# Forward pass of a transformer with several attention kinds and feed-forward blocks

A Trainium2 kernel in raw Bass, and a series of changes to it. Each change is traced through the code, then its result is given.

The kernel keeps the residual stream `h` in SBUF and runs norms, several kinds of attention, a gated linear attention and feed-forward blocks over 512 tokens. The sync queue streams weight chunks into two `raw` slots, and `pool` splits each chunk into a rounded part `wh` and a remainder `wl`. `mm3` then adds each K tile of a projection as three matmuls into one of eight PSUM banks. The scalar and vector engines take the banks out, apply activations, masks, softmax and residual adds, and hand tiles back to the tensor engine. Explicit semaphores with running counts, such as `w_loaded`, `w_split`, `w_used` and the groups made by `sems`, order every hand-over between the queues.

## The inputs

The reference program's inputs, by name, type and shape:

~~~text
x: float32 [1, 512, 1024]
attn_norm: float32 [2, 1024]
ffn_norm: float32 [2, 1024]
final_norm: float32 [1024]
e_w_in: float32 [1, 1024, 1952]
e_q_norm: float32 [1, 256]
e_kv_norm: float32 [1, 128]
e_w_uq: float32 [1, 256, 768]
e_w_ukv: float32 [1, 128, 1024]
e_w_out: float32 [1, 1024, 1024]
o_w_qkv: float32 [1, 1024, 1280]
o_sinks: float32 [1, 16]
o_w_out: float32 [1, 1024, 1024]
f_w_gate_up: float32 [2, 1024, 5632]
f_w_down: float32 [2, 2816, 1024]
a_norm_2: float32 [1, 1024]
a_w_in_2: float32 [1, 1024, 3088]
a_w_gate_up_2: float32 [1, 16, 512]
a_b_gate_2: float32 [1, 512]
a_head_norm_2: float32 [1, 256]
a_w_out_2: float32 [1, 1024, 1024]
kv_norm_2: float32 [1024]
w_kv_2: float32 [1024, 2048]
k_norm_2: float32 [64]
b_norm_2: float32 [1, 1024]
b_w_q_2: float32 [1, 1024, 1024]
b_q_norm_2: float32 [1, 64]
b_lambda_2: float32 [1, 4, 64]
b_head_norm_2: float32 [1, 128]
b_w_out_2: float32 [1, 1024, 1024]
mlp_norm_2: float32 [2, 1024]
mlp_w1_2: float32 [2, 1024, 4096]
mlp_w2_2: float32 [2, 4096, 1024]
~~~

## The kernel

This version passes the check below. Parts that the changes do not touch are left out, as marked.

~~~python
from contextlib import ExitStack
import numpy as np
import concourse.bass as bass
from concourse import mybir
F32 = mybir.dt.float32
F32R = mybir.dt.float32r
U32 = mybir.dt.uint32
ACT = mybir.ActivationFunctionType
ALU = mybir.AluOpType
P = 128
TOK = 512
TB = TOK // P
D = 1024
KD = D // P
EPS = 1e-6
FF = 2816
HALF_FF = FF // 2
KF = HALF_FF // P
HID = 4096
HALF_HID = HID // 2
KH = HALF_HID // P
MASKED = -1e30
LAMBDA_INIT = 0.8 - 0.6 * float(np.exp(-0.3))
GLA_TAU = 16.0
SLOT = KD * 256
LEVELS = (64, 32, 16, 8, 4, 2, 1)
GAINS = {}
# ... lines 28 to 33 left out
NGAINS = _at
class Stage:
    def __init__(self, base, iters, body, tail=()):
        self.base, self.iters, self.body, self.tail = base, iters, body, tail
        self.step = len(body)
        self.count = iters * len(body) + len(tail)
        assert iters == 1 or self.step % 2 == 0
def same(base, array, elems, n, first=0):
    if n == 1:
        return Stage(base, 1, [(array, elems, first, 0)])
    tail = [(array, elems, first + n - 1, 0)] if n % 2 else []
    return Stage(base, n // 2, [(array, elems, first, 2), (array, elems, first + 1, 2)], tail)
def turns(eng, iters, body):
    body(0)
    if iters > 1:
        with eng.Fori(1, iters) as i:
            body(i)
def each_chunk(eng, st, fn):
    def body(i):
        for u, entry in enumerate(st.body):
            fn(entry, i, st.base + st.step * i + u, (st.base + u) % 2,
               (st.base + u) // 2 + (st.step // 2) * i + 1 if st.iters > 1 else (st.base + u) // 2 + 1,
               st.step * i + u)
    turns(eng, st.iters, body)
    for u, entry in enumerate(st.tail):
        c = st.base + st.iters * st.step + u
        fn(entry, 0, c, c % 2, c // 2 + 1, c - st.base)
class Mark:
    def __init__(self, sem, base):
        self.sem, self.base = sem, base
def wait_for(eng, mark, value):
    if isinstance(mark, Mark):
        eng.wait_ge(mark.sem, value + mark.base)
    else:
        eng.wait_ge(mark, value)
def wait_past(eng, mark, value):
    if not isinstance(value, int) or value > 0:
        wait_for(eng, mark, value)
def build(nc, dram):
    with ExitStack() as ctx:
        _build(nc, dram, ctx)
def _build(nc, dram, ctx):
    chunks = 0
    ORDER = []
    def stage(make, *args):
        nonlocal chunks
        st = make(chunks, *args)
        ORDER.append(st)
        chunks += st.count
        return st
    W = dram
# ... lines 85 to 111 left out
    def sb(name, shape, dt=F32):
        return ctx.enter_context(nc.sbuf_tensor(name, shape, dt))
    def sem(name):
        return ctx.enter_context(nc.semaphore(name))
# ... lines 116 to 119 left out
    wh = [sb(f"wh{i}", [P, SLOT], F32R) for i in range(2)]
    wl = [sb(f"wl{i}", [P, SLOT], F32R) for i in range(2)]
    sq = sb("sq", [P, 4, TOK])
    rstd = sb("rstd", [P, TOK])
    xf = sb("xf", [P, 2, TOK])
    gains = sb("gains", [P, NGAINS])
    ident = sb("ident", [P, P])
    ones = sb("ones", [P, P])
    blockones = sb("blockones", [P, P])
    eps = sb("eps", [P, 1])
    small = sb("small", [P, 64])
    arena_base = (nc.sbuf_base + 63) // 64 * 64
    def area(name, specs, start=arena_base):
        at, out = start, []
        for n, shape, dt in specs:
            size = int(np.prod(shape[1:])) * 4
            out.append(nc.alloc_sbuf_tensor_at(f"{name}_{n}", list(shape), dt, offset=at))
            at += (size + 63) // 64 * 64
        assert at <= nc.sbuf_usable_end, (name, at, nc.sbuf_usable_end)
        return out, at
    (oh, ol), arena_rest = area("mix", [("oh", (P, KD, TOK), F32R), ("ol", (P, KD, TOK), F32R)])
    (e_cqh, e_cql, e_ckh, e_ckl, e_q0, e_q1, e_k0, e_k1, e_v0, e_v1, e_p, e_t0, e_t1, e_causal, e_ropeq), _ = area("mla", [
         ("cqh", (P, 2, TOK), F32R), ("cql", (P, 2, TOK), F32R),
         ("ckh", (P, 1, TOK), F32R), ("ckl", (P, 1, TOK), F32R),
         ("q0", (P, 2, TOK), F32), ("q1", (P, 2, TOK), F32),
         ("k0", (P, 2, TOK), F32), ("k1", (P, 2, TOK), F32),
         ("v0", (P, TB, P), F32), ("v1", (P, TB, P), F32),
         ("p", (P, 4, TOK), F32), ("t0", (P, TB, TOK), F32), ("t1", (P, TB, TOK), F32),
         ("causal", (P, TOK), F32), ("ropeq", (P, TOK), F32)], arena_rest)
    (d_q0, d_q1, d_k0, d_k1, d_v0, d_v1, d_p, d_t0, d_t1, d_b0, d_b1), _ = area("dil", [
        ("q0", (P, TOK), F32), ("q1", (P, TOK), F32), ("k0", (P, TOK), F32), ("k1", (P, TOK), F32),
        ("v0", (P, TB, P), F32), ("v1", (P, TB, P), F32),
        ("p", (P, 4, TOK), F32), ("t0", (P, TB, TOK), F32), ("t1", (P, TB, TOK), F32),
        ("b0", (P, 2, TOK), F32), ("b1", (P, 2, TOK), F32)], arena_rest)
    (s_q0, s_q1, s_k, s_v, s_p, s_t0, s_t1, s_b0, s_b1, s_neg0, s_neg1, s_es), _ = area("swa", [
        ("q0", (P, TOK), F32), ("q1", (P, TOK), F32), ("k", (P, TOK), F32), ("v", (P, TB, P), F32),
        ("p", (P, 4, TOK), F32), ("t0", (P, TB, TOK), F32), ("t1", (P, TB, TOK), F32),
        ("b0", (P, 2, 256), F32), ("b1", (P, 2, 256), F32), ("neg0", (P, 2), F32),
        ("neg1", (P, 2), F32), ("es", (P, 8), F32)], arena_rest)
    (hidh, hidl), _ = area("ffn", [("hidh", (P, KH, TOK), F32R), ("hidl", (P, KH, TOK), F32R)])
    (g_b, g_z, g_wg, g_q, g_k, g_v, g_g, g_tmp, g_e, g_ks0, g_ks1, g_qs0, g_qs1, g_at, g_qe, g_kt,
     g_ktt, g_s, g_masks, g_reset, g_y, g_cum), _ = area("gla", [
         ("b", (P, 4, TOK), F32), ("z", (16, TOK), F32), ("wg", (16, TOK), F32),
         ("q", (P, TOK), F32), ("k", (P, TOK), F32), ("v", (P, TB, 256), F32),
         ("g", (P, 2, TOK), F32), ("tmp", (P, TOK), F32), ("e", (P, TOK), F32),
         ("ks0", (P, TOK), F32), ("ks1", (P, TOK), F32), ("qs0", (P, TOK), F32),
         ("qs1", (P, TOK), F32), ("at", (P, TOK), F32), ("qe", (P, TOK), F32),
         ("kt", (P, TOK), F32), ("ktt", (P, TOK), F32), ("s", (P, 256), F32),
         ("masks", (P, 8, P), U32), ("reset", (P, TOK), F32), ("y", (P, 2, TOK), F32),
         ("cum", (P, TOK), F32)], arena_rest)
    (f_kh, f_kl, f_o, f_q0, f_q1, f_k0, f_k1, f_v0, f_v1, f_p, f_t, f_causal, f_raw, f_lam), _ = area("diff", [
        ("kh", (P, KD, TOK), F32R), ("kl", (P, KD, TOK), F32R), ("o", (P, KD, TOK), F32),
        ("q0", (P, TOK), F32), ("q1", (P, TOK), F32), ("k0", (P, TOK), F32), ("k1", (P, TOK), F32),
        ("v0", (P, TB, P), F32), ("v1", (P, TB, P), F32), ("p", (P, 8, TOK), F32),
        ("t", (P, TB, TOK), F32), ("causal", (P, TOK), F32), ("raw", (P, 2, TOK), F32),
        ("lam", (P, 260), F32)])
    rsum, rinv, nmax, lamr = small[:, 0:8], small[:, 8:16], small[:, 16:24], small[:, 24:28]
    lam = small[:, 32:40]
    kc_tab, ks_tab = xf[:, 0, :], xf[:, 1, :]
    ps = ctx.enter_context(nc.psum_tensor("ps", [P, 8, TOK], F32))
    A0, A1, T_BANK, O_BANK = 0, 1, 6, 7
    S_BANKS = 2
    w_loaded = [sem("w_loaded0"), sem("w_loaded1")]
    w_rounded = sem("w_rounded")
    w_split = sem("w_split")
    w_used = sem("w_used")
    x_loaded = sem("x_loaded")
    const_loaded = sem("const_loaded")
    consts_made = sem("consts_made")
    out_stored = sem("out_stored")
    def sems(tag, names):
        return {n: sem(f"{tag}_{n}") for n in names.split()}
    block = ctx.enter_context(nc.Block())
    def stand_alone(ins):
        return ins.wait_op(consts_made, 2, "sem-ge")
    def mm3(pe, out, sh, sl, mh, ml, start, stop):
        pe.matmul(out, sh, mh, start=start, stop=False)
        pe.matmul(out, sh, ml, start=False, stop=False)
        return pe.matmul(out, sl, mh, start=False, stop=stop)
    def chunk_w(slot, kt, cols):
        n = kt * cols
        return (wh[slot][:, 0:n].rearrange("p (k n) -> p k n", k=kt),
                wl[slot][:, 0:n].rearrange("p (k n) -> p k n", k=kt))
    norm_sems = sems("norm", "squared summed logged rstd scaled rounded split")
    resid_sems = sems("resid", "added")
    up_sems = sems("up", "acted made rounded split")
    counted = {}
    def marks(group, adds):
        out = {}
        for name, n in adds.items():
            key = (id(group), name)
            out[name] = Mark(group[name], counted.get(key, 0))
            counted[key] = counted.get(key, 0) + n
        return out
    class Norm:
        def __init__(self, nt, src, outs):
            n = nt * max(1, len(outs))
            self.s = marks(norm_sems, dict(squared=nt, summed=nt, logged=1, rstd=1, scaled=n,
                                           rounded=nt * len(outs), split=nt * len(outs)))
            self.nt, self.src = nt, src
            self.outs, self.bank = outs, T_BANK
    def norm_act(act, N, ready):
# ... lines 222 to 224 left out
        for t in range(N.nt):
            if t >= 4:
                wait_for(act, s["summed"], t - 3)
            act.activation(sq[:, t % 4, :], N.src(t), ACT.Square).then_inc(s["squared"].sem, 1)
        wait_for(act, s["summed"], N.nt)
        act.activation(rstd[:, :], ps[:, N.bank, :], ACT.Ln, bias=eps[:, 0:1],
                       scale=1.0 / (N.nt * P)).then_inc(s["logged"].sem, 1)
        wait_for(act, s["logged"], 1)
        act.activation(rstd[:, :], rstd[:, :], ACT.Exp, scale=-0.5).then_inc(s["rstd"].sem, 1)
        m = 0
        for high, _, _ in N.outs:
# ... lines 236 to 239 left out
    def norm_dve(dve, N, ready=()):
# ... lines 241 to 246 left out
        todo = [(hi, lo, g, t) for hi, lo, g in N.outs for t in range(N.nt)]
        def scale(m):
            _, _, g, t = todo[m]
            if m >= 2:
                wait_for(dve, s["split"], m - 1)
            dve.scalar_tensor_tensor(out=xf[:, m % 2, :], in0=N.src(t), scalar=gains[:, g + t:g + t + 1],
                                     in1=rstd[:, :], op0=ALU.mult, op1=ALU.mult).then_inc(s["scaled"].sem, 1)
        scale(0)
        for m, (hi, lo, g, t) in enumerate(todo):
# ... lines 256 to 260 left out
    def norm_pe(pe, N):
        s = N.s
        for t in range(N.nt):
            wait_for(pe, s["squared"], t + 1)
            pe.matmul(ps[:, N.bank, :], ones[:, :], sq[:, t % 4, :], start=(t == 0),
                      stop=(t == N.nt - 1)).then_inc(s["summed"].sem, 1)
    class Resid:
        def __init__(self, st, kt, nt, xs, ready, before=0, prev=None):
            self.st, self.kt, self.nt, self.xs, self.ready = st, kt, nt, xs, ready
            self.added = marks(resid_sems, dict(added=st.count))["added"]
            self.before, self.prev, self.read, self.per = before, prev, self.added, 1
    def banks_read(pe, X, n):
        if isinstance(n, int) and n < 2:
            if X.prev:
                wait_for(pe, X.prev.read, X.prev.per * (X.prev.st.count + n - 1))
        else:
            wait_for(pe, X.read, X.per * (n - 1))
# ... lines 278 to 292 left out
    def resid_dve(dve, R):
        def one(entry, i, c, slot, uses, n):
            par = slot
            dve.wait_ge(w_used, c + 1)
            to = h[:, bass.ds(n * R.nt, R.nt), :] if not isinstance(n, int) else h[:, n * R.nt:(n + 1) * R.nt, :]
            dve.tensor_tensor(to, to, ps[:, 2 * par:2 * par + R.nt, :], ALU.add).then_inc(R.added.sem, 1)
        each_chunk(dve, R.st, one)
    class Up:
        def __init__(self, st, ready, swiglu, prev=None):
            self.st, self.ready, self.swiglu, self.prev = st, ready, swiglu, prev
            n = st.count * (1 if swiglu else 2)
            self.s = marks(up_sems, dict(acted=n, made=n, rounded=n, split=n))
            self.read, self.per = (self.s["made"], 1) if swiglu else (self.s["acted"], 2)
    def at_tile(buf, n):
        return buf[:, n, :] if isinstance(n, int) else buf[:, bass.ds(n, 1), :].rearrange("p a t -> p (a t)")
# ... lines 308 to 321 left out
    def up_act(act, U):
        s = U.s
        def one(entry, i, c, slot, uses, n):
            par = slot
            act.wait_ge(w_used, c + 1)
            if U.swiglu:
                wait_past(act, s["made"], n - 1)
                act.activation(sq[:, par, :], ps[:, 2 * par, :], ACT.Silu).then_inc(s["acted"].sem, 1)
                wait_for(act, s["made"], n + 1)
                act.activation(at_tile(hidh, n), sq[:, 2 + par, :], ACT.Copy).then_inc(s["rounded"].sem, 1)
            else:
                for j in range(2):
                    wait_past(act, s["made"], 2 * n + j - 1)
                    act.activation(sq[:, j, :], ps[:, 2 * par + j, :], ACT.Relu).then_inc(s["acted"].sem, 1)
                for j in range(2):
                    wait_for(act, s["made"], 2 * n + j + 1)
                    act.activation(at_tile(hidh, 2 * n + j), sq[:, 2 + j, :], ACT.Copy).then_inc(s["rounded"].sem, 1)
        each_chunk(act, U.st, one)
    def up_dve(dve, U):
# ... lines 341 to 390 left out
    def latents_dve(dve):
        dve.wait_ge(w_used, st_ein.base + 2)
        dve.wait_ge(rope_loaded, 32)
        for t, tab in enumerate((kc_tab, ks_tab)):
            dve.tensor_tensor(k_rot[64:P, t, :], ps[64:P, 3 + t, :], tab[64:P, :],
                              ALU.mult).then_inc(lat["roped"], 1)
        dve.wait_ge(lat["roped"], 2)
        dve.tensor_tensor(k_rot[64:P, 2, :], k_rot[64:P, 0, :], k_rot[64:P, 1, :],
                          ALU.add).then_inc(lat["roped"], 1)
    rope_loaded = sem("rope_loaded")
    key_placed = sem("key_placed")
    ATT_ALL = ("q_staged k_staged v_staged scored masked exped inverted normed turned pt_copied pv_done "
           "o_rounded o_taken")
    ATT_MORE = {"mla": "", "dil": " tab_loaded0 tab_loaded1", "swa": " tab_loaded0 tab_loaded1 es",
# ... lines 405 to 407 left out
    def attention(tag, kind, st, pairs, scale, q, k, v, p, pt, tab, first_out):
        A = Att()
        A.kind, A.st, A.pairs, A.scale, A.first_out = kind, st, pairs, scale, first_out
        A.q, A.k, A.v, A.p, A.pt, A.tab = q, k, v, p, pt, tab
        A.s = sems(tag, ATT_ALL + ATT_MORE[kind])
        return A
    CAUSAL = [(0, (i + 1) * P) for i in range(TB)]
    BAND = [(max(i - 1, 0) * P, (i + 1) * P) for i in range(TB)]
    def span(A, i):
        return BAND[i] if A.kind == "swa" else CAUSAL[i]
    def heads_q(A, st, hh, i):
        if A.kind == "mla":
            return A.q[st][:, hh, i * P:(i + 1) * P]
        return A.q[st][64 * hh:64 * hh + 64, i * P:(i + 1) * P]
    def heads_k(A, st, hh, i):
        a, b = span(A, i)
        if A.kind == "mla":
            return A.k[st][:, hh, a:b]
        return A.k[st][64 * hh:64 * hh + 64, a:b]
    def table(A, st, hh, i):
        a, b = span(A, i)
        if A.kind in ("mla", "diff"):
            return A.tab[st][:, TOK - (b - a):TOK]
        full = 256 if A.kind == "swa" else TOK
        return A.tab[st][:, hh, full - (b - a):full]
    def attention_steps(eng, A, project, step):
        n = A.pairs
        project(0, 0, 0, 0)
        project(0, 0, 0, 1)
        def body(i):
            for u in range(2):
                step(2 * i + u, u, i, (2 * i + u + 1, 1 - u, i + u))
        turns(eng, n // 2 - 1, body)
        i = n // 2 - 1
        step(n - 2, 0, i, (n - 1, 1, i))
        step(n - 1, 1, i, None)
# ... lines 444 to 534 left out
        def turn_p(p, hh, units):
            for i in range(TB):
                a, b = span(A, i)
                u = units * p + (4 * hh if units == 8 else 0) + i
                pe.wait_ge(s["normed"], u + 1)
                wait_past(pe, s["pt_copied"], u)
                for j in range((b - a) // P):
                    last = pe.transpose(ps[:, T_BANK, j * P:(j + 1) * P],
                                        A.p[:, i, j * P:(j + 1) * P], ident[:, :])
                last.then_inc(s["turned"], 1)
# ... lines 545 to 585 left out
    def att_act(act, A, ready=()):
# ... lines 587 to 589 left out
        def proj(p, st, turn, part):
# ... lines 591 to 617 left out
            else:
                if part == 0:
                    for j in range(2):
                        act.wait_ge(s["raw_staged"], 2 * p + j + 1)
                        act.activation(sq[:, j, :], f_raw[:, j, :], ACT.Square).then_inc(s["squared"], 1)
                else:
                    act.wait_ge(w_used, c + 1)
                    act.activation(A.v[st][:, :, :], ps[:, A0, :].rearrange("p (a b) -> p a b", a=TB),
                                   ACT.Copy).then_inc(s["v_staged"], 1)
                    for j in range(2):
                        act.wait_ge(sums_made, 2 * p + j + 1)
                        wait_past(act, s["k_staged" if j else "q_staged"], p)
                        act.activation(sq[:, 2 + j, :], ps[:, A1 - j, :], ACT.Ln, bias=eps[:, 0:1],
                                       scale=1.0 / 64).then_inc(s["logged"], 1)
                        act.wait_ge(s["logged"], 2 * p + j + 1)
                        act.activation(sq[:, 2 + j, :], sq[:, 2 + j, :], ACT.Exp, scale=-0.5)\
                           .then_inc(s["rooted"], 1)
        def exps(p, hh):
            for i in range(TB):
# ... lines 637 to 639 left out
                slot = (4 * hh if kind == "diff" else 0) + i
                act.wait_ge(s["masked"], u + 1)
                act.activation(A.p[:, slot, 0:b - a], A.p[:, slot, 0:b - a], ACT.Exp, scale=-1.0,
                               bias=nmax[:, row:row + 1], accum_out=rsum[:, row:row + 1])\
# ... lines 644 to 682 left out
    def att_dve(dve, A, ready=()):
# ... lines 684 to 686 left out
        def proj(p, st, turn, part):
            if kind == "swa":
                if part == 0:
                    wait_past(dve, s["masked"], 8 * (p - 1))
                    g = GAINS["sinks"] + 2 * p
                    src = gains[:, g:g + 2] if isinstance(p, int) else gains[:, bass.ds(g, 2)]
                    dve.tensor_scalar(A.neg[st][:, :], src, -1.0, None, ALU.mult).then_inc(sinks_ready, 1)
                return
            c = A.st.base + 2 * p + part
# ... lines 696 to 717 left out
        def mask(p, st, turn, hh):
            for i in range(TB):
                a, b = span(A, i)
                u = 8 * p + 4 * hh + i
                row = 4 * hh + i
                slot = (4 * hh if kind == "diff" else 0) + i
                dve.wait_ge(s["scored"], u + 1)
                if kind in ("dil", "swa") and hh == 0 and i == 0:
                    dve.wait_ge(s[f"tab_loaded{st}"], 16 * (turn + 1))
                    if kind == "swa":
                        dve.wait_ge(sinks_ready, p + 1)
                if kind == "diff":
                    wait_past(dve, s["turned"], 4 * (p - 1) + i + 1)
                    wait_past(dve, s["normed"], 4 * p)
                else:
                    wait_past(dve, s["turned"], u - 3)
                if u_is_late(p, hh):
                    dve.wait_ge(s["exped"], exped_before(A, p, hh))
                start = A.neg[st][:, hh:hh + 1] if kind == "swa" else 3e38
                stand_alone(dve.tensor_tensor_reduce(
                    A.p[:, slot, 0:b - a], ps[:, S_BANKS + i, 0:b - a], table(A, st, hh, i), -A.scale,
                    start, ALU.add, ALU.min, nmax[:, row:row + 1])).then_inc(s["masked"], 1)
            if kind == "swa":
                dve.wait_ge(s["masked"], 8 * p + 4 * hh + 4)
                dve.tensor_scalar(s_es[:, 4 * hh:4 * hh + 4], nmax[:, 4 * hh:4 * hh + 4],
                                  A.neg[st][:, hh:hh + 1], None, ALU.subtract).then_inc(s["es"], 1)
        def u_is_late(p, hh):
            return not (isinstance(p, int) and p == 0)
        def exped_before(A, p, hh):
            per = 10 if A.kind == "swa" else 8
            return per * p + (per // 2) * hh - per // 2
        def norm(p, hh):
            per = 10 if kind == "swa" else 8
            dve.wait_ge(s["exped"], per * p + (per // 2) * (hh + 1))
            r = slice(4 * hh, 4 * hh + 4)
            if kind == "swa":
                dve.tensor_tensor(rsum[:, r], rsum[:, r], s_es[:, r], ALU.add).then_inc(s["es"], 1)
                dve.wait_ge(s["es"], 2 * (2 * p + hh) + 2)
            dve.reciprocal(rinv[:, r], rsum[:, r]).then_inc(s["inverted"], 1)
            dve.wait_ge(s["inverted"], 2 * p + hh + 1)
            for i in range(TB):
                a, b = span(A, i)
                dve.tensor_scalar(A.p[:, i, 0:b - a], A.p[:, i, 0:b - a], rinv[:, 4 * hh + i:4 * hh + i + 1],
                                  None, ALU.mult).then_inc(s["normed"], 1)
        def norm_diff(p):
            dve.wait_ge(s["exped"], 8 * p + 8)
            dve.reciprocal(rinv[:, 0:8], rsum[:, 0:8]).then_inc(s["inverted"], 1)
            dve.wait_ge(s["inverted"], 2 * p + 1)
            dve.tensor_scalar(lamr, rinv[:, 4:8], lam[:, 7:8], None, ALU.mult).then_inc(s["inverted"], 1)
            for i in range(TB):
                a, b = span(A, i)
                dve.tensor_scalar(A.p[:, i, 0:b - a], A.p[:, i, 0:b - a], rinv[:, i:i + 1], None,
                                  ALU.mult).then_inc(p_scaled, 1)
            dve.wait_ge(s["inverted"], 2 * p + 2)
            for i in range(TB):
                a, b = span(A, i)
                dve.wait_ge(p_scaled, 4 * p + i + 1)
                dve.scalar_tensor_tensor(out=A.p[:, i, 0:b - a], in0=A.p[:, 4 + i, 0:b - a],
                                         scalar=lamr[:, i:i + 1], in1=A.p[:, i, 0:b - a],
                                         op0=ALU.mult, op1=ALU.add).then_inc(s["normed"], 1)
        def step(p, st, turn, nx):
            mask(p, st, turn, 0)
# ... lines 780 to 825 left out
    def swa_kv_act(act):
        act.wait_ge(kv_keys, 1)
        act.activation(s_k[:, :], ps[:, A1, :], ACT.Copy).then_inc(kv_taken, 1)
        act.wait_ge(w_used, st_okv.base + 1)
        act.activation(s_v[:, :, :], ps[:, O_BANK, :].rearrange("p (a b) -> p a b", a=TB), ACT.Copy)\
           .then_inc(kv_taken, 1)
    def final_dve(dve):
        wait_for(dve, n_fin.s["rstd"], 1)
        for t in range(KD):
            g = GAINS["final"] + t
            dve.scalar_tensor_tensor(out=h[:, t, :], in0=h[:, t, :], scalar=gains[:, g:g + 1],
                                     in1=rstd[:, :], op0=ALU.mult, op1=ALU.mult)\
               .then_inc(n_fin.s["scaled"].sem, 1)
    G = sems("gla", "tables z_taken pre_made biased absed exped1 logged lowered combined scanned "
             "q_taken k_taken v0_made v_taken g_taken cum_taken diff e ks qs products merged zeroed "
             "eb qe dlast elast kt_made kt_turned ktt_taken upd_made state out_made squared summed "
             "hlogged hrstd hy hy2 rounded split")
    def bview(x, s_):
        return x.rearrange("p (n b) -> p n b", b=2 * s_)
    def gla_gate_pe(pe):
        c = st_z.base
        w_h, w_l = chunk_w(c % 2, KD, P)
        pe.wait_ge(w_split, c + 1)
        for k in range(KD):
            wait_for(pe, n_a.s["split"], k + 1)
            last = mm3(pe, ps[:, 0, :], w_h[:, k, :], w_l[:, k, :], xh[:, k, :], xl[:, k, :],
                       k == 0, k == KD - 1)
        last.then_inc(w_used, 1)
        pe.wait_ge(G["z_taken"], 1)
        pe.wait_ge(G["tables"], 48)
        for hd in range(4):
            pe.matmul(ps[:, 4 + hd, :], g_wg[:, hd * P:(hd + 1) * P], g_z[:, :], start=True, stop=True)\
              .then_inc(G["pre_made"], 1)
    def gla_gate_act(act):
        wait_for(act, n_a.s["rstd"], 1)
        act.dma_start(g_wg[:, :], dram["a_gate_up"]).then_inc(G["tables"], 16)
        act.dma_start(g_masks[:, :, :], dram["level_masks"].rearrange("p (a b) -> p a b", a=8))\
           .then_inc(G["tables"], 16)
        act.dma_start(g_reset[:, :], dram["scan_reset"]).then_inc(G["tables"], 16)
        act.wait_ge(w_used, st_z.base + 1)
        act.activation(g_z[:, :], ps[0:16, 0, :], ACT.Copy).then_inc(G["z_taken"], 1)
        for hd in range(4):
            act.wait_ge(G["pre_made"], hd + 1)
            g = GAINS["b_gate"] + hd
            act.activation(sq[:, hd, :], ps[:, 4 + hd, :], ACT.Identity, bias=gains[:, g:g + 1])\
               .then_inc(G["biased"], 1)
        for hd in range(4):
            act.wait_ge(G["biased"], hd + 1)
            wait_past(act, G["combined"], hd)
            act.activation(g_tmp[:, :], sq[:, hd, :], ACT.Abs).then_inc(G["absed"], 1)
            act.wait_ge(G["absed"], hd + 1)
            act.activation(g_tmp[:, :], g_tmp[:, :], ACT.Exp, scale=-1.0).then_inc(G["exped1"], 1)
            act.wait_ge(G["exped1"], hd + 1)
            act.activation(g_tmp[:, :], g_tmp[:, :], ACT.Ln, bias=1.0).then_inc(G["logged"], 1)
    def gla_gate_dve(dve):
        dve.memset(g_at[:, :], 0.0).then_inc(G["zeroed"], 1)
        for buf in (g_ks0, g_ks1, g_qs0, g_qs1):
            dve.memset(buf[:, :], 0.0).then_inc(G["zeroed"], 1)
        dve.wait_ge(G["tables"], 48)
        for hd in range(4):
            dve.wait_ge(G["logged"], hd + 1)
            dve.scalar_tensor_tensor(out=sq[:, hd, :], in0=sq[:, hd, :], scalar=0.0, in1=g_tmp[:, :],
                                     op0=ALU.min, op1=ALU.subtract).then_inc(G["combined"], 1)
            dve.wait_ge(G["combined"], hd + 1)
            dve.tensor_tensor_scan(g_b[:, hd, :], g_reset[:, :], sq[:, hd, :], 0.0, ALU.mult, ALU.add)\
               .then_inc(G["scanned"], 1)
    NL = len(LEVELS) + 1
    KS, QS = (g_ks0, g_ks1), (g_qs0, g_qs1)
    def gla_pe(pe):
        def body(hd):
# ... lines 896 to 925 left out
            for lv in range(NL):
                n = NL * hd + lv
                kk, qq = (KS[lv % 2], QS[lv % 2]) if lv < NL - 1 else (g_k, g_q)
                if lv < NL - 1:
                    pe.wait_ge(G["ks"], (NL - 1) * hd + lv + 1)
                    pe.wait_ge(G["qs"], (NL - 1) * hd + lv + 1)
                wait_past(pe, G["merged"], n - 1)
                for t in range(TB):
# ... lines 934 to 945 left out
            for t in range(TB):
# ... lines 947 to 956 left out
                if t < TB - 1:
                    pe.matmul(ps[:, 5, 0:256], g_ktt[:, t * P:(t + 1) * P], g_v[:, t, :],
                              start=True, stop=True).then_inc(G["upd_made"], 1)
            for dv in range(2):
                pe.wait_ge(G["squared"], 2 * hd + dv + 1)
# ... lines 962 to 964 left out
    def gla_act(act):
        def body(hd):
# ... lines 967 to 969 left out
            wait_past(act, G["qe"], hd)
            act.activation(g_q[:, :], ps[:, 0, :], ACT.Copy, scale=float(P) ** -0.5).then_inc(G["q_taken"], 1)
            for j in range(2):
                if j == 0:
# ... lines 974 to 984 left out
            for lv, s_ in enumerate(LEVELS):
# ... lines 986 to 989 left out
                d, e = bview(g_tmp[:, :], s_), bview(g_e[:, :], s_)
                act.activation(e[:, :, 0:s_], d[:, :, 0:s_], ACT.Exp, scale=-1.0 / GLA_TAU).then_inc(G["e"], 1)
                act.activation(e[:, :, s_:2 * s_], d[:, :, s_:2 * s_], ACT.Exp, scale=1.0 / GLA_TAU)\
                   .then_inc(G["e"], 1)
            wait_past(act, G["state"], 3 * hd)
            act.wait_ge(G["cum_taken"], hd + 1)
            act.wait_ge(G["qs"], (NL - 1) * (hd + 1))
            act.activation(g_e[:, :], g_cum[:, :], ACT.Exp, scale=1.0 / GLA_TAU).then_inc(G["eb"], 1)
            act.wait_ge(G["dlast"], hd + 1)
            act.activation(g_tmp[:, :], g_tmp[:, :], ACT.Exp, scale=1.0 / GLA_TAU).then_inc(G["elast"], 1)
            act.wait_ge(G["kt_turned"], hd + 1)
            wait_past(act, G["upd_made"], 3 * hd)
# ... lines 1002 to 1009 left out
            act.wait_ge(G["hlogged"], hd + 1)
            act.activation(rstd[:, :], rstd[:, :], ACT.Exp, scale=-0.5).then_inc(G["hrstd"], 1)
            for dv in range(2):
                act.wait_ge(G["hy2"], 2 * hd + dv + 1)
                act.activation(at_tile(oh, 2 * hd + dv), g_y[:, dv, :], ACT.Copy).then_inc(G["rounded"], 1)
        turns(act, 4, body)
    def gla_dve(dve):
        def body(hd):
# ... lines 1018 to 1020 left out
            wait_past(dve, G["products"], NL * hd)
            dve.tensor_copy(g_k[:, :], ps[:, 1, :]).then_inc(G["k_taken"], 1)
            if isinstance(hd, int):
                dve.wait_ge(G["scanned"], 4)
                dve.wait_ge(G["zeroed"], 5)
            wait_past(dve, G["state"], 3 * hd)
            dve.tensor_copy(g_cum[:, :], at_tile(g_b, hd)).then_inc(G["cum_taken"], 1)
            dve.wait_ge(G["cum_taken"], hd + 1)
            dve.wait_ge(G["q_taken"], hd + 1)
            dve.wait_ge(G["k_taken"], hd + 1)
            wait_past(dve, G["out_made"], 4 * hd)
            def merge(lv):
                n = NL * hd + lv
                dve.wait_ge(G["products"], n + 1)
                wait_past(dve, G["merged"], n)
                stand_alone(dve.copy_predicated(
                    g_at[:, :].rearrange("p (a b) -> p a b", a=TB),
                    g_masks[:, lv:lv + 1, :].broadcast_to([P, TB, P]),
                    ps[:, 2 + lv % 2, :].rearrange("p (a b) -> p a b", a=TB)))\
                   .then_inc(G["merged"], 1)
            for lv, s_ in enumerate(LEVELS):
                n = (NL - 1) * hd + lv
                b = bview(g_cum[:, :], s_)
                ref = b[:, :, s_ - 1:s_].broadcast_to([P, TOK // (2 * s_), 2 * s_])
                wait_past(dve, G["e"], 2 * n)
                dve.tensor_tensor(bview(g_tmp[:, :], s_), b, ref, ALU.subtract).then_inc(G["diff"], 1)
                if lv > 0:
                    merge(lv - 1)
                dve.wait_ge(G["e"], 2 * n + 2)
                if lv >= 2:
                    dve.wait_ge(G["products"], NL * hd + lv - 1)
                e = bview(g_e[:, :], s_)
                dve.tensor_tensor(bview(KS[lv % 2][:, :], s_)[:, :, 0:s_], bview(g_k[:, :], s_)[:, :, 0:s_],
                                  e[:, :, 0:s_], ALU.mult).then_inc(G["ks"], 1)
                dve.tensor_tensor(bview(QS[lv % 2][:, :], s_)[:, :, s_:2 * s_],
                                  bview(g_q[:, :], s_)[:, :, s_:2 * s_], e[:, :, s_:2 * s_],
                                  ALU.mult).then_inc(G["qs"], 1)
            b4 = g_cum[:, :].rearrange("p (a b) -> p a b", a=TB)
            last4 = b4[:, :, P - 1:P].broadcast_to([P, TB, P])
# ... lines 1060 to 1063 left out
            dve.wait_ge(G["eb"], hd + 1)
            dve.tensor_tensor(g_qe[:, :], g_q[:, :], g_e[:, :], ALU.mult).then_inc(G["qe"], 1)
            merge(NL - 1)
            dve.wait_ge(G["elast"], hd + 1)
            dve.tensor_tensor(g_kt[:, :], g_k[:, :], g_tmp[:, :], ALU.mult).then_inc(G["kt_made"], 1)
            for t in range(TB - 1):
                dve.wait_ge(G["upd_made"], 3 * hd + t + 1)
                if t == 0:
                    dve.tensor_copy(g_s[:, :], ps[:, 5, 0:256]).then_inc(G["state"], 1)
                else:
                    dve.wait_ge(G["out_made"], 4 * hd + t + 1)
                    dve.wait_ge(G["state"], 3 * hd + t)
                    dve.scalar_tensor_tensor(out=g_s[:, :], in0=g_s[:, :],
                                             scalar=g_e[:, t * P + P - 1:t * P + P], in1=ps[:, 5, 0:256],
                                             op0=ALU.mult, op1=ALU.add).then_inc(G["state"], 1)
            dve.wait_ge(G["hrstd"], hd + 1)
            dve.wait_ge(G["g_taken"], 2 * hd + 2)
            for dv in range(2):
                g = GAINS["a_head"] + dv
                dve.scalar_tensor_tensor(out=g_y[:, dv, :], in0=ps[:, 6 + dv, :], scalar=gains[:, g:g + 1],
                                         in1=rstd[:, :], op0=ALU.mult, op1=ALU.mult).then_inc(G["hy"], 1)
            for dv in range(2):
                dve.wait_ge(G["hy"], 2 * hd + dv + 1)
                dve.tensor_tensor(g_y[:, dv, :], g_y[:, dv, :], g_g[:, dv, :], ALU.mult).then_inc(G["hy2"], 1)
            for dv in range(2):
                dve.wait_ge(G["rounded"], 2 * hd + dv + 1)
# ... lines 1090 to 1095 left out
    L = sems("lam", "loaded dots exped made")
    H = sems("hn", "squared summed logged rooted scaled rounded split")
    def lambda_act(act):
        wait_for(act, n_b.s["rstd"], 1)
        act.dma_start(f_lam[:, 0:256], dram["lambda_rows"]).then_inc(L["loaded"], 16)
        act.dma_start(f_causal[:, :], dram["tab_causal"]).then_inc(L["loaded"], 16)
        act.wait_ge(L["dots"], 2)
        act.activation(lam[:, 2:4], lam[:, 0:2], ACT.Exp).then_inc(L["exped"], 1)
    def lambda_dve(dve):
# ... lines 1105 to 1111 left out
        dve.wait_ge(L["made"], 1)
        dve.tensor_scalar(lam[:, 7:8], lam[:, 4:5], -LAMBDA_INIT, None, ALU.add).then_inc(L["made"], 1)
        dve.tensor_scalar(lam[:, 5:6], gains[:, GAINS["b_head"]:GAINS["b_head"] + 1], 1.0 - LAMBDA_INIT,
                          None, ALU.mult).then_inc(L["made"], 1)
        dve.wait_ge(L["made"], 3)
    def headnorm_act(act):
        def square(t):
            wait_past(act, H["summed"], t - 1)
            act.activation(sq[:, t % 2, :], f_o[:, t, :], ACT.Square).then_inc(H["squared"], 1)
        act.wait_ge(a_diff.s["o_taken"], 8)
        square(0)
# ... lines 1123 to 1134 left out
    def headnorm_pe(pe):
        for t in range(8):
            pe.wait_ge(H["squared"], t + 1)
            wait_past(pe, H["logged"], t - 3)
            pe.matmul(ps[:, t % 4, :], ones[:, :], sq[:, t % 2, :], start=True, stop=True)\
              .then_inc(H["summed"], 1)
    def headnorm_dve(dve):
        for t in range(8):
            dve.wait_ge(H["rooted"], t + 1)
            wait_past(dve, H["split"], t - 1)
            dve.scalar_tensor_tensor(out=xf[:, t % 2, :], in0=f_o[:, t, :], scalar=lam[:, 5:6],
                                     in1=sq[:, 2 + t % 2, :], op0=ALU.mult, op1=ALU.mult)\
               .then_inc(H["scaled"], 1)
            dve.wait_ge(H["rounded"], t + 1)
            dve.tensor_tensor(xl[:, t, :], xf[:, t % 2, :], xh[:, t, :].bitcast(F32), ALU.subtract)\
               .then_inc(H["split"], 1)
    def norm_of(*outs):
        return Norm(KD, hsrc, [(hi, lo, GAINS[g]) for hi, lo, g in outs])
    def halves(stages, ready, swiglu, kt):
        ups, downs = [], []
        for up, down in stages:
            ups.append(Up(up, ready, swiglu, prev=downs[-1] if downs else None))
            downs.append(Resid(down, kt, 1, (hidh, hidl), ups[-1].s["split"], prev=ups[-1]))
        return ups, downs
    n_ffn, n_mlp, u_ffn, r_ffn, u_mlp, r_mlp = [], [], [], [], [], []
    def add_ffn(layer):
        n_ffn.append(norm_of((xh, xl, f"ffn{layer}")))
        ups, downs = halves(st_ffn[2 * layer:2 * layer + 2], n_ffn[-1].s["split"], True, KF)
        u_ffn.extend(ups)
        r_ffn.extend(downs)
    def add_mlp(layer):
        n_mlp.append(norm_of((xh, xl, f"mlp{layer}")))
        ups, downs = halves(st_mlp[2 * layer:2 * layer + 2], n_mlp[-1].s["split"], False, KH)
        u_mlp.extend(ups)
        r_mlp.extend(downs)
# ... lines 1170 to 1184 left out
    CONSTS = 6
    @block.sync
    def _(sp):
        sp.dma_start(h[:, :, :], dram["x_t"].rearrange("p (a b) -> p a b", a=KD)).then_inc(x_loaded, 16)
        sp.dma_start(gains[:, :], dram["gains"]).then_inc(const_loaded, 16)
        sp.dma_start(ident[:, :], dram["ident"]).then_inc(const_loaded, 16)
        sp.dma_start(blockones[:, :], dram["blockones"]).then_inc(const_loaded, 16)
        sp.dma_start(e_causal[:, :], dram["tab_causal"]).then_inc(const_loaded, 16)
        sp.dma_start(e_ropeq[:, :], dram["rope_q"]).then_inc(const_loaded, 16)
        def load(entry, i, c, slot, uses, n):
            array, elems, first, step = entry
            wait_past(sp, w_split, c - 1)
            sp.dma_start(raw[slot][:, 0:elems], array[first + step * i]).then_inc(w_loaded[slot], 16)
        for st in ORDER:
            each_chunk(sp, st, load)
        wait_for(sp, r_mlp[3].added, KD)
        sp.dma_start(dram["out_t"].rearrange("p (a b) -> p a b", a=KD), h[:, :, :]).then_inc(out_stored, 16)
        sp.wait_ge(out_stored, 16)
    @block.gpsimd
    def _(pool):
        def split(entry, i, c, slot, uses, n):
            elems = entry[1]
            pool.wait_ge(w_loaded[slot], 16 * uses)
            wait_past(pool, w_used, c - 1)
            stand_alone(pool.tensor_scalar(wh[slot][:, 0:elems], raw[slot][:, 0:elems], 1.0, 1.0,
                                           ALU.mult, ALU.mult))\
                .then_inc(w_rounded, 1)
            pool.wait_ge(w_rounded, c + 1)
            pool.tensor_tensor(wl[slot][:, 0:elems], raw[slot][:, 0:elems],
                               wh[slot][:, 0:elems].bitcast(F32), ALU.subtract).then_inc(w_split, 1)
        for st in ORDER:
            each_chunk(pool, st, split)
    @block.tensor
    def _(pe):
        pe.wait_ge(consts_made, 2)
        pe.wait_ge(const_loaded, 80)
        norm_pe(pe, n_attn0)
        latents_pe(pe)
        norm_pe(pe, n_cq)
        norm_pe(pe, n_ck)
        att_pe(pe, a_mla, [(n_cq.s["split"], 2), (n_ck.s["split"], 1), (key_placed, 4)])
# ... lines 1226 to 1253 left out
    def _(act):
        act.wait_ge(consts_made, 2)
        act.wait_ge(const_loaded, 80)
        norm_act(act, n_attn0, [(x_loaded, 16)])
# ... lines 1258 to 1284 left out
    def _(dve):
        dve.memset(ones[:, :], 1.0).then_inc(consts_made, 1)
        dve.memset(eps[:, :], EPS).then_inc(consts_made, 1)
        dve.wait_ge(const_loaded, 80)
        norm_dve(dve, n_attn0)
# ... lines 1290 to 1320 left out
def panels(w, column_lists):
    out = []
    for cols in column_lists:
        part = w[:, cols]
        out.append(part.reshape(part.shape[0] // P, P, -1).transpose(1, 0, 2).reshape(P, -1))
    return np.ascontiguousarray(np.stack(out))
def shape_constants():
# ... lines 1328 to 1342 left out
    dil = []
    for hd in range(8):
        slope = 2.0 ** (-(hd + 1))
        dil.append(np.where(valid, (logs - slope * off) * 8.0, MASKED))
    dil = np.stack(dil).reshape(4, 2, P, TOK).transpose(0, 2, 1, 3).reshape(4, P, 2 * TOK).astype(f)
    dist = q + P - np.arange(2 * P)[None, :]
    ok = (dist >= 0) & (dist < 128)
    swa = []
    for pair in range(8):
        for hd in (pair, pair + 8):
            swa.append(np.where(ok, -(2.0 ** (-8.0 * (hd + 1) / 16)) * dist * 8.0, MASKED))
    swa = np.stack(swa).reshape(8, 2, P, 2 * P).transpose(0, 2, 1, 3).reshape(8, P, 4 * P).astype(f)
    j, i = np.arange(P)[:, None], np.arange(P)[None, :]
    masks = [(j // (2 * s) == i // (2 * s)) & (j % (2 * s) < s) & (i % (2 * s) >= s) for s in LEVELS]
    masks.append(j == i)
    masks = np.stack(masks, 1).reshape(P, -1).astype(np.uint32)
    reset = np.ones((P, TOK), f)
    reset[:, ::P] = 0.0
    blocks = np.zeros((P, P), f)
    blocks[:64, :64] = 1.0
    blocks[64:, 64:] = 1.0
    return {"rope_q": rope_q, "rope_k": rope_k, "tab_causal": causal, "tab_dil": dil, "tab_swa": swa,
            "level_masks": masks, "scan_reset": reset, "ident": np.eye(P, dtype=f), "blockones": blocks}
def lay_out(v):
    a = {k: np.asarray(x) for k, x in v.items()}
    r = np.arange
    arrays = dict(shape_constants())
    arrays["x_t"] = np.ascontiguousarray(a["x"][0].T.reshape(KD, P, TOK).transpose(1, 0, 2).reshape(P, -1))
    w = a["e_w_in"][0]
    kr = r(384, 416)
    krs = np.concatenate([r(400, 416), r(384, 400)])
# ... lines 1374 to 1385 left out
    def wide(m):
        return panels(m, [r(256 * i, 256 * i + 256) for i in range(m.shape[1] // 256)])
# ... lines 1388 to 1424 left out
    def tiles(vec):
        return vec.reshape(-1, P).T
    def twice(vec):
        return np.concatenate([vec, vec])[:, None]
# ... lines 1429 to 1441 left out
def kernel(**inputs):
# ... lines 1443 to 1446 left out
    dram = {n: nc.dram_tensor("in_" + n, list(x.shape), mybir.dt.from_np(x.dtype), kind="ExternalInput").ap()
            for n, x in arrays.items()}
    dram["out_t"] = nc.dram_tensor("out_t", [P, KD * TOK], F32, kind="ExternalOutput").ap()
# ... lines 1450 to 1453 left out
~~~

## The check

Each version is built for the chip and then run in the instruction-level simulator with its race detector on. The run must end, and the outputs must be finite and agree with the reference within bounds. A version can fail by a data race (a PSUM bank conflict among them), a semaphore race, a deadlock, NaN or inf, wrong values, a read of memory that it has not written, or a refusal by the build. The simulator fills memory that was never written with NaN and refuses most reads of bytes that still belong to an earlier tile.

## Change 1, to the kernel above

~~~diff
--- before.py
+++ after.py
@@ -734,9 +734,9 @@
                 if u_is_late(p, hh):
                     dve.wait_ge(s["exped"], exped_before(A, p, hh))
                 start = A.neg[st][:, hh:hh + 1] if kind == "swa" else 3e38
-                stand_alone(dve.tensor_tensor_reduce(
-                    A.p[:, slot, 0:b - a], ps[:, S_BANKS + i, 0:b - a], table(A, st, hh, i), -A.scale,
-                    start, ALU.add, ALU.min, nmax[:, row:row + 1])).then_inc(s["masked"], 1)
+                dve.tensor_tensor_reduce(A.p[:, slot, 0:b - a], ps[:, S_BANKS + i, 0:b - a],
+                                         table(A, st, hh, i), -A.scale, start, ALU.add, ALU.min,
+                                         nmax[:, row:row + 1]).then_inc(s["masked"], 1)
             if kind == "swa":
                 dve.wait_ge(s["masked"], 8 * p + 4 * hh + 4)
                 dve.tensor_scalar(s_es[:, 4 * hh:4 * hh + 4], nmax[:, 4 * hh:4 * hh + 4],
~~~

The change issues the `tensor_tensor_reduce` in `mask` without the `stand_alone` wrapper, so that the instruction no longer carries its own wait on `consts_made`. Two things are to be checked: whether the waits on `scored`, `turned` and `exped` in front of the instruction still hold it back, and whether none of its operands depends on `consts_made` reaching 2.

Each score unit has the number `u = 8 * p + 4 * hh + i`. The read of bank `S_BANKS + i` stands behind `dve.wait_ge(s["scored"], u + 1)`. Outside `diff`, slot `i` of `A.p` was last held by unit u - 4, and `wait_past(dve, s["turned"], u - 3)` needs units 0 to u - 4 transposed. In `diff`, counts `4 * (p - 1) + i + 1` of `turned` and `4 * p` of `normed` cover the earlier pair. For later pairs `exped_before` gives 8p + 4hh - 4, or 10p + 5hh - 5 for `swa`, so the exponentials that read `nmax` are done. The diff leaves every one of these waits in front of the instruction.

`consts_made` is raised twice, by the memsets of `ones` and `eps` that open the vector block. The instruction touches `A.p`, `ps`, the table, `nmax` and, for `swa`, `A.neg`; `sinks_ready` at `p + 1` covers `A.neg`. None of these lies in `ones` or `eps`, so the dropped wait guarded no operand.

Verdict: it passes the check.

Result: the version passed the check.

## Change 2, on top of change 1

This one passes the check and is taken as given; a later change starts from it.

~~~diff
--- before.py
+++ after.py
@@ -4,7 +4,7 @@
 from concourse import mybir
 F32 = mybir.dt.float32
 F32R = mybir.dt.float32r
-U32 = mybir.dt.uint32
+U8 = mybir.dt.uint8
 ACT = mybir.ActivationFunctionType
 ALU = mybir.AluOpType
 P = 128
@@ -132,7 +132,7 @@
     def area(name, specs, start=arena_base):
         at, out = start, []
         for n, shape, dt in specs:
-            size = int(np.prod(shape[1:])) * 4
+            size = int(np.prod(shape[1:])) * (1 if dt == U8 else 4)
             out.append(nc.alloc_sbuf_tensor_at(f"{name}_{n}", list(shape), dt, offset=at))
             at += (size + 63) // 64 * 64
         assert at <= nc.sbuf_usable_end, (name, at, nc.sbuf_usable_end)
@@ -165,7 +165,7 @@
          ("ks0", (P, TOK), F32), ("ks1", (P, TOK), F32), ("qs0", (P, TOK), F32),
          ("qs1", (P, TOK), F32), ("at", (P, TOK), F32), ("qe", (P, TOK), F32),
          ("kt", (P, TOK), F32), ("ktt", (P, TOK), F32), ("s", (P, 256), F32),
-         ("masks", (P, 8, P), U32), ("reset", (P, TOK), F32), ("y", (P, 2, TOK), F32),
+         ("masks", (P, 8, P), U8), ("reset", (P, TOK), F32), ("y", (P, 2, TOK), F32),
          ("cum", (P, TOK), F32)], arena_rest)
     (f_kh, f_kl, f_o, f_q0, f_q1, f_k0, f_k1, f_v0, f_v1, f_p, f_t, f_causal, f_raw, f_lam), _ = area("diff", [
         ("kh", (P, KD, TOK), F32R), ("kl", (P, KD, TOK), F32R), ("o", (P, KD, TOK), F32),
@@ -190,8 +190,6 @@
     def sems(tag, names):
         return {n: sem(f"{tag}_{n}") for n in names.split()}
     block = ctx.enter_context(nc.Block())
-    def stand_alone(ins):
-        return ins.wait_op(consts_made, 2, "sem-ge")
     def mm3(pe, out, sh, sl, mh, ml, start, stop):
         pe.matmul(out, sh, mh, start=start, stop=False)
         pe.matmul(out, sh, ml, start=False, stop=False)
@@ -1033,10 +1031,9 @@
                 n = NL * hd + lv
                 dve.wait_ge(G["products"], n + 1)
                 wait_past(dve, G["merged"], n)
-                stand_alone(dve.copy_predicated(
-                    g_at[:, :].rearrange("p (a b) -> p a b", a=TB),
-                    g_masks[:, lv:lv + 1, :].broadcast_to([P, TB, P]),
-                    ps[:, 2 + lv % 2, :].rearrange("p (a b) -> p a b", a=TB)))\
+                dve.copy_predicated(g_at[:, :].rearrange("p (a b) -> p a b", a=TB),
+                                    g_masks[:, lv:lv + 1, :].broadcast_to([P, TB, P]),
+                                    ps[:, 2 + lv % 2, :].rearrange("p (a b) -> p a b", a=TB))\
                    .then_inc(G["merged"], 1)
             for lv, s_ in enumerate(LEVELS):
                 n = (NL - 1) * hd + lv
@@ -1206,8 +1203,7 @@
             elems = entry[1]
             pool.wait_ge(w_loaded[slot], 16 * uses)
             wait_past(pool, w_used, c - 1)
-            stand_alone(pool.tensor_scalar(wh[slot][:, 0:elems], raw[slot][:, 0:elems], 1.0, 1.0,
-                                           ALU.mult, ALU.mult))\
+            pool.tensor_scalar(wh[slot][:, 0:elems], raw[slot][:, 0:elems], 1.0, 1.0, ALU.mult, ALU.mult)\
                 .then_inc(w_rounded, 1)
             pool.wait_ge(w_rounded, c + 1)
             pool.tensor_tensor(wl[slot][:, 0:elems], raw[slot][:, 0:elems],
@@ -1355,7 +1351,7 @@
     j, i = np.arange(P)[:, None], np.arange(P)[None, :]
     masks = [(j // (2 * s) == i // (2 * s)) & (j % (2 * s) < s) & (i % (2 * s) >= s) for s in LEVELS]
     masks.append(j == i)
-    masks = np.stack(masks, 1).reshape(P, -1).astype(np.uint32)
+    masks = np.stack(masks, 1).reshape(P, -1).astype(np.uint8)
     reset = np.ones((P, TOK), f)
     reset[:, ::P] = 0.0
     blocks = np.zeros((P, P), f)
~~~

## Change 3, on top of change 2

~~~diff
--- before.py
+++ after.py
@@ -852,7 +852,7 @@
         pe.wait_ge(G["z_taken"], 1)
         pe.wait_ge(G["tables"], 48)
         for hd in range(4):
-            pe.matmul(ps[:, 4 + hd, :], g_wg[:, hd * P:(hd + 1) * P], g_z[:, :], start=True, stop=True)\
+            pe.matmul(ps[:, 1 + hd, :], g_wg[:, hd * P:(hd + 1) * P], g_z[:, :], start=True, stop=True)\
               .then_inc(G["pre_made"], 1)
     def gla_gate_act(act):
         wait_for(act, n_a.s["rstd"], 1)
~~~

The change makes the four gate matmuls in `gla_gate_pe` write PSUM banks `1 + hd` where they wrote banks `4 + hd`. Two things are to be checked: whether `gla_gate_act` reads, after each `pre_made` count, the bank that the matching matmul wrote, and whether no matmul writes a bank that another engine may still be reading.

The gate matmul for `hd` now writes bank `1 + hd`, so the four write banks 1, 2, 3 and 4 and bring `pre_made` to 1, 2, 3 and 4. `gla_gate_act` waits for `hd + 1` and reads `ps[:, 4 + hd, :]`, banks 4, 5, 6 and 7. Its first read, at count 1, takes bank 4, which among the gate matmuls only the one for `hd = 3` fills, and that matmul's own count is 4.

Both waits of `gla_gate_pe` on `z_taken` and `tables` stand before the loop; inside it there is none. The first matmul raises `pre_made` to 1, the activation for `hd = 0` is released onto bank 4, and PE goes on through banks 2 and 3 to write bank 4. Nothing orders that write and that read.

The Trainium skill's PSUM page states that the hardware does not arbitrate two engines on one bank and quadrant. Reads of banks 5, 6 and 7 are a second fault, as no gate matmul fills them, but the race arises already at the first activation.

Verdict: it fails with a data race.

Result: the version failed with a data race.

~~~text
PsumBankConflict: PSUM bank conflict (core 0): Activation READ(ps) and the earlier PE WRITE(ps) both use PSUM bank 4, partitions 0-31, and nothing orders them: the earlier instruction is PE instruction #5335 and engine Activation is only synchronized with PE instructions through #5332. Two engines may not access one 2048-byte PSUM bank within the same 32-partition quadrant at the same time, reads included and whether or not their bytes overlap (here partitions 0-127 on PE and 0-127 on Activation): the bank is one single-ported RAM per partition and the hardware does not arbitrate. On trn2 the NEFF runs to completion and NRT reports TRAINIUM_NC_ERROR_TYPE_PSUM_COLLISION (NRT_EXEC_COMPLETED_WITH_ERR, code 1004), a colliding read can return corrupted data and a colliding Activation or DVE write is mostly dropped; measured for every pairing of a PE write, an Activation read or write and a DVE read or write in one block, clean across quadrants and across banks. Order the two with a semaphore wait, or put them on different banks. (neuron-cc's scheduler fences such pairs, in a pass concourse does not run; Tile serializes the accesses to each PSUM bank.)
[cut]
~~~

## Change 4, to the kernel above

~~~diff
--- before.py
+++ after.py
@@ -1206,8 +1206,7 @@
             elems = entry[1]
             pool.wait_ge(w_loaded[slot], 16 * uses)
             wait_past(pool, w_used, c - 1)
-            stand_alone(pool.tensor_scalar(wh[slot][:, 0:elems], raw[slot][:, 0:elems], 1.0, 1.0,
-                                           ALU.mult, ALU.mult))\
+            pool.tensor_scalar(wh[slot][:, 0:elems], raw[slot][:, 0:elems], 1.0, 1.0, ALU.mult, ALU.mult)\
                 .then_inc(w_rounded, 1)
             pool.wait_ge(w_rounded, c + 1)
             pool.tensor_tensor(wl[slot][:, 0:elems], raw[slot][:, 0:elems],
~~~

The change issues the `tensor_scalar` in `split` on `pool` without the `stand_alone` wrapper, so that the instruction no longer carries its own wait on `consts_made`. Two things are to be checked: whether the waits on `w_loaded` and `w_used` still hold back its read of `raw` and its write of `wh`, and whether nothing it touches depends on `consts_made` reaching 2.

For chunk `c`, `split` waits for `w_loaded[slot]` at `16 * uses`, with `uses` equal to `c // 2 + 1`. Each load adds 16, and the load of chunk c + 2 waits for `w_split` at c + 1, so one load at a time counts on each slot's semaphore and the full count means that `raw[slot]` has landed. `wh[slot]` last held chunk c - 2; `wait_past(pool, w_used, c - 1)` requires chunks 0 to c - 2 to have been used. For chunks 0 and 1 no earlier user exists, and `wait_past` skips the wait. The `tensor_tensor` behind it still waits for `w_rounded` at `c + 1` before it reads `wh`.

`consts_made` is raised by two vector memsets, of `ones` and of `eps`. The `tensor_scalar` reads `raw[slot]` and the two immediates 1.0 and writes `wh[slot]`. If `pool` rounds a chunk before those memsets end, it touches none of their bytes, and PE still opens with `pe.wait_ge(consts_made, 2)`. Every operand of the instruction keeps its ordering.

Verdict: it passes the check.

Result: the version passed the check.
